# A change to a kernel

A Trainium2 kernel in raw Bass. Each change is traced through the code before it is run; then its result is given, and at the end why.

## The inputs

From the reference program:

~~~python
D_MODEL = 1024
BATCH = 1
SEQ = 512
DEPTH = 2
ATT_WIDTH = D_MODEL // 2
ATT_DIM = 64
ATT_HEADS = ATT_WIDTH // ATT_DIM
ATT_KV_HEADS = 2
KV_WIDTH = ATT_KV_HEADS * ATT_DIM
ROPE_DIM = ATT_DIM // 4
ROPE_THETA = 500000.0
CMP_BLOCK = 32
CMP_STRIDE = 16
SEL_BLOCK = 64
SEL_TOPK = 16
WINDOW = 512
Q_BLOCK = 128
FORCE_BONUS = 1.0e4
M_WIDTH = D_MODEL - ATT_WIDTH
M_HEADS = 4
M_DIM = M_WIDTH // M_HEADS
M_CHUNK = 64
M_CONV = 4
D_FF = ((8 * D_MODEL // 3 + 127) // 128) * 128
FFN_CONV = 3
RMS_EPS = 1e-6
IN_SIZES = (ATT_WIDTH, KV_WIDTH, KV_WIDTH, KV_WIDTH, KV_WIDTH, KV_WIDTH, KV_WIDTH,
            3 * ATT_HEADS, 2 * M_WIDTH, M_WIDTH, 2 * M_HEADS, M_WIDTH)
IN_COLS = sum(IN_SIZES)
kernel_name = 'hybrid_nsa_mlstm_convffn_adaln'
_drawn_inputs = setup_inputs
def setup_inputs(seed: int = 0) -> dict:
    key = jax.random.key(seed)
    ks = jax.random.split(key, 24)
    n = jax.random.normal
    L_ = DEPTH
    x = n(ks[0], (BATCH, SEQ, D_MODEL), jnp.float32)
    c = n(ks[1], (BATCH, D_MODEL), jnp.float32)
    offset = jax.random.randint(ks[2], (BATCH, 1), 0, 4096, dtype=jnp.int32)
    positions = offset + jnp.arange(SEQ, dtype=jnp.int32)[None, :]
    f_bias = jnp.linspace(3.0, 6.0, M_HEADS, dtype=jnp.float32)[None, :] + 0.1 * n(ks[3], (L_, M_HEADS))
    i_bias = 0.1 * n(ks[4], (L_, M_HEADS))
    return {
        'x': x,
        'c': c,
        'positions': positions,
        'norm1_g': 1.0 + 0.05 * n(ks[5], (L_, D_MODEL)),
        'norm2_g': 1.0 + 0.05 * n(ks[6], (L_, D_MODEL)),
        'ada_w': n(ks[7], (L_, D_MODEL, 6 * D_MODEL)) * (0.5 * D_MODEL ** -0.5),
        'ada_b': 0.02 * n(ks[8], (L_, 6 * D_MODEL)),
        'w_in': n(ks[9], (L_, D_MODEL, IN_COLS)) * D_MODEL ** -0.5,
        'cmp_pos': 0.1 * n(ks[10], (L_, 2, CMP_BLOCK, ATT_DIM)),
        'cmp_w1': n(ks[11], (L_, 2, CMP_BLOCK * ATT_DIM, ATT_DIM)) * (CMP_BLOCK * ATT_DIM) ** -0.5,
        'cmp_w2': n(ks[12], (L_, 2, ATT_DIM, ATT_DIM)) * ATT_DIM ** -0.5,
        'att_norm_g': 1.0 + 0.05 * n(ks[13], (L_, ATT_WIDTH)),
        'm_conv_w': n(ks[14], (L_, M_CONV, 2 * M_WIDTH)) * M_CONV ** -0.5,
        'm_conv_b': 0.02 * n(ks[15], (L_, 2 * M_WIDTH)),
        'm_gate_b': jnp.concatenate([i_bias, f_bias], axis=-1),
        'm_norm_g': 1.0 + 0.05 * n(ks[16], (L_, M_WIDTH)),
        'w_out': n(ks[17], (L_, D_MODEL, D_MODEL)) * D_MODEL ** -0.5,
        'ffn_up': n(ks[18], (L_, D_MODEL, 2 * D_FF)) * D_MODEL ** -0.5,
        'ffn_conv_w': n(ks[19], (L_, FFN_CONV, D_FF)) * FFN_CONV ** -0.5,
        'ffn_conv_b': 0.02 * n(ks[20], (L_, D_FF)),
        'ffn_down': n(ks[21], (L_, D_FF, D_MODEL)) * D_FF ** -0.5,
        'final_g': 1.0 + 0.05 * n(ks[22], (D_MODEL,)),
    }
def setup_inputs(seed=0):
    import zlib
    import numpy as np
    out = dict(_drawn_inputs(seed))
    spreads = {}
    factors = {'norm2_g': 2.8, 'att_norm_g': 3.295, 'm_conv_b': 8.0, 'm_norm_g': 3.756, 'ffn_conv_b': 8.0}
    for name, (base, spread) in spreads.items():
        noise = np.random.default_rng([zlib.crc32(name.encode()), seed]).standard_normal(out[name].shape)
        drawn = base * np.exp(spread * noise) if base else spread * noise
        out[name] = __import__('jax').numpy.asarray(drawn.astype(out[name].dtype))
    for name, factor in factors.items():
        out[name] = (out[name] * factor).astype(out[name].dtype)
    return out
~~~

## The kernel

This version passes the check below. Parts that the changes do not touch are left out, as marked.

~~~python
from contextlib import ExitStack
import numpy as np
import concourse.bass as bass
from concourse import mybir
dt = mybir.dt
F32, F32R, BF16 = dt.float32, dt.float32r, dt.bfloat16
ALU = mybir.AluOpType
ACT = mybir.ActivationFunctionType
AX = mybir.AxisListType
P = 128
D = 1024
T = 512
# ... lines 13 to 17 left out
NH, DH, NG = 8, 64, 2
R = NH // NG
MH, MD = 4, 128
# ... lines 21 to 31 left out
PARS = [("ada_b", 48), ("norm1_g", KD), ("norm2_g", KD), ("m_conv_w", 4 * KD), ("cmp_pos", CB),
        ("ffn_conv_b", KF), ("m_conv_b", KD), ("ffn_conv_w", 3 * KF), ("att_norm_g", KD // 2),
        ("m_norm_g", KD // 2)]
AB, N1, N2, MW, CP, FB, MB, FW, MG = (sum(n for _, n in PARS[:i]) for i in range(9))
NPAR = sum(n for _, n in PARS)
U_QKV, U_MV, U_MO, U_MQK, U_OUT, U_UP, U_DOWN, UNITS = 0, 6, 8, 10, 14, 18, 40, 52
SLOT = 2048
RAW, HI = 3, 2
AUNITS = 24
ARING = 4
EARLY = 8
DOWN_K = [(0, 8), (8, 15), (15, 22)]
# ... lines 44 to 49 stand in the diff
T_BANK = (4, 5, 7, 6)
NW = NH * TT
BH = 2
NB = NH // BH
BW = BH * TT
W_OFF = [0, 512, 896, 1152]
W_ALL = 1280
NEXT_AT = {20: 0, 21: 1, 22: 2, 23: 3, 24: 4, 26: 5, 28: 6, 30: 7}
def slot_of(u):
    return (u + (u >= U_DOWN)) % RAW
def slot_need(u):
    before = [v for v in range(u) if slot_of(v) == slot_of(u)]
    return before[-1] + 1 if before else max(v for v in range(UNITS) if slot_of(v) == slot_of(u)) - UNITS + 1
def build(nc, x, c, positions, norm1_g, norm2_g, ada_w, ada_b, w_in, cmp_pos, cmp_w1, cmp_w2,
          att_norm_g, m_conv_w, m_conv_b, m_gate_b, m_norm_g, w_out, ffn_up, ffn_conv_w,
          ffn_conv_b, ffn_down, final_g, out):
    ctx = ExitStack()
    with ctx:
        cursor = [16512]
        def place(name, shape, dtype=F32, at=None):
            size = int(np.prod(shape[1:])) * (2 if dtype == BF16 else 4)
            if at is None:
                at = cursor[0]
# ... lines 73 to 79 stand in the diff
        h_lo = place("h_lo", [P, KD, T], F32R)
        raw_at = cursor[0]
        w_raw = place("w_raw", [P, RAW, SLOT])
        w_lo = place("w_lo", [P, RAW, SLOT], F32R, at=raw_at)
        w_hi = place("w_hi", [P, HI, SLOT], F32R)
        sq = place("sq", [P, T])
        diag = place("diag", [P, TT, P], at=cursor[0] - 4 * T)
        hm_at = cursor[0]
        hm = place("hm", [P, 3, T])
# ... lines 89 to 95 stand in the diff
        ones = place("ones", [P, P])
        eps = place("eps", [P, 1])
        ms = place("ms", [P, TT])
        root = place("root", [P, TT])
        tiny = place("tiny", [P, 1])
        par_all = place("par_all", [P, 4, P])
        par = place("par", [P, NPAR])
        cact = place("cact", [P, KD])
        mod = place("mod", [P, 48])
        am = place("am", [P, 2, KD])
        cos = place("cos", [P, TT, 2, HALF])
        sin = place("sin", [P, TT, 2, HALF])
        cmask = place("cmask", [P, TT, NCP])
        gate_b = place("gate_b", [MH, L, 2])
        ada_at = cursor[0]
        a_raw = place("a_raw", [P, 2, SLOT])
        union = cursor[0]
        hid_hi = place("hid_hi", [P, KF, T], F32R)
        hid_lo = place("hid_lo", [P, KF, T], F32R)
        end = cursor[0]
# ... lines 116 to 118 left out
            def place(self, name, shape, dtype=F32):
                size = (int(np.prod(shape[1:])) * 4 + 31) // 32 * 32
                t = place(name, shape, dtype, at=self.at)
                self.at += size
                assert self.at <= self.stop, (name, self.at - self.stop)
                return t
        mix = Region(union, end)
        tok_at = mix.at
        tok = mix.place("tok", [P, NJ, TT, P])
        qk = place("qk", [P, NJ, T], F32R, at=tok_at)
        mw = place("mw", [P, 3, T], at=tok_at)
        mws = place("mws", [P, 2, W_ALL], at=tok_at + 3 * T * 4)
        v_sw = mix.place("v_sw", [P, TT, 2, NG, DH + 1])
        v_m = mix.place("v_m", [P, TT, MH, MD + 1])
        mixt_at = mix.at
        mixt = mix.place("mixt", [P, TT, D])
        a_mix = place("a_mix", [P, 2, SLOT], at=mixt_at)
        a_slot = [a_raw[:, 0, :], a_raw[:, 1, :], a_mix[:, 0, :], a_mix[:, 1, :]]
        mqk_at = mix.at
# ... lines 138 to 144 stand in the diff
        pT = place("pT", [P, TT, 2, P], at=late)
        gif = mix.place("gif", [P, TT, NGATE + 2 * MH])
        asum0 = place("asum0", [P, 2, T], at=mixt_at - 8256)
        a_mqk = place("a_mqk", [P, 2, SLOT], at=mqk_at)
        a_tok = place("a_tok", [P, 2, SLOT], at=tok_at + 16384)
        a_early = a_slot + [a[:, i, :] for a in (a_mqk, a_tok) for i in range(2)]
        xtok = place("xtok", [P, TT, D], at=tok_at)
        otok = place("otok", [P, TT, D], at=mixt_at)
        prow = place("prow", [P, 4, P], at=late)
        pos_i = place("pos_i", [P, TT], dt.int32, at=late + 4096)
        ang = place("ang", [P, TT, HALF], at=late + 4096 + 64)
        angn = place("angn", [P, TT, HALF], at=late + 4096 + 64 + 128)
        posf = place("posf", [P, TT], at=late + 4096 + 64 + 256)
        invf = place("invf", [P, HALF], at=late + 4096 + 64 + 288)
        over = place("over", [P, TT, HALF], at=late + 4096 + 64 + 320)
# ... lines 160 to 166 stand in the diff
        csc = place("csc", [P, TT, NH, NCP], at=hm_at)
        hidk = att.place("hidk", [DH, NG, NCP])
        hidv = att.place("hidv", [DH, NG, 4, NCP])
        kcmp = att.place("kcmp", [P, NG, NCP])
        vcmp = att.place("vcmp", [P, NG, R, DH])
        w2 = att.place("w2", [DH, 2, DH])
        cmx = att.place("cmx", [P, TT, NH])
        csum = att.place("csum", [P, TT, NH])
        nmx = att.place("nmx", [P, NB, TT, BH, 2])
        coef = att.place("coef", [P, 2, TT])
        acol = att.place("acol", [P, 2, TT, MH])
# ... lines 178 to 181 left out
        ffn = Region(ada_at, union)
        fy = ffn.place("fy", [P, 2, T])
        ft = ffn.place("ft", [P, 2, T])
        psum = ctx.enter_context(nc.psum_tensor("psum", [P, 8, T], F32))
# ... lines 186 to 217 left out
        s_qm0, s_qm = sem("s_qm0"), sem("s_qm")
# ... lines 219 to 261 left out
        for i, tile in enumerate(tiles):
            row = 0
            for name, src in tile:
                loads.append((i, row, src))
                where[name] = i * P + row
                row += src.shape[0]
            assert row <= P
            tile_rows.append(row)
# ... lines 270 to 373 left out
        def _(pool):
            g = nc.gpsimd
            g.memset(ident[:], 0.0)
# ... lines 377 to 379 left out
            g.memset(ones[:], 1.0)
# ... lines 381 to 383 left out
            for m in (ident, identb):
# ... lines 385 to 394 left out
            def low(l, u, i=0):
                pool.wait_ge(s_hi, l * UNITS + i * BODY + (u + 1))
                g.tensor_tensor(w_lo[:, slot_of(u), :], w_raw[:, slot_of(u), :],
                                w_hi[:, u % HI, :].bitcast(F32), ALU.subtract).then_inc(s_lo, 1)
            def low_part(l, u, n):
                pool.wait_ge(s_hi, l * UNITS + u + 1)
                g.tensor_tensor(w_lo[:, slot_of(u), 0:n], w_raw[:, slot_of(u), 0:n],
                                w_hi[:, u % HI, 0:n].bitcast(F32), ALU.subtract).then_inc(s_lo, 1)
            def square(first, norm, c8):
                pool.wait_ge(s_xu, first + c8 + 1)
                if c8 == 0:
                    pool.wait_ge(s_ss, norm)
                    g.tensor_tensor(hm[:, 2, :], xT[:, 0, :], xT[:, 0, :], ALU.mult)
                else:
                    g.tensor_tensor(sq[:], xT[:, c8, :], xT[:, c8, :], ALU.mult)
# ... lines 410 to 414 left out
                    pool.drain()
            for c8 in range(KD - 2):
                square(0, 0, c8)
            with pool.Fori(0, L) as l:
                low(l, 0)
                pool.wait_ge(s_ss, 2 * l + 1)
                low(l, 1)
                g.memset(v_sw[:, :, :, :, DH:DH + 1], 1.0)
                g.memset(v_m[:, :, :, MD:MD + 1], 1.0)
                pool.drain().then_inc(s_vone, 1)
                for u in range(2, 16):
                    if u == U_OUT + 1:
                        unit_used(pool, l, U_OUT - 1)
                        for h in range(BH, NH):
                            q = qk[0:DH, h, :].bitcast(F32)
                            g.tensor_tensor(qm[0:DH, h, :], q, ones[0:DH, 0:1].broadcast_to([DH, T]), ALU.mult)\
                                .then_inc(s_qm, 1)
                    if u in (4, 5):
                        low_part(l, u, 4 * 288)
                    else:
                        low(l, u)
                for h in range(NH):
                    pool.wait_ge(s_gated, l * NH + h + 1)
                    o3 = mixt[:, :, h * DH:(h + 1) * DH]
                    for br in range(2):
                        g.tensor_tensor(o3, o3, t12[:, h % 2, br], ALU.add)
                        if br == 0:
                            pool.drain()
                    pool.drain()
                    if h >= 1:
                        pool.wait_ge(s_asq, l * NH + h)
                    g.tensor_tensor(sqb[:], o3, o3, ALU.mult).then_inc(s_comb, 1)
# ... lines 447 to 453 left out
                def hidden_low(l, f, i, idx):
                    pool.wait_ge(s_fhi, l * KF + i * BODY + (f + 1))
                    g.tensor_tensor(hid_lo[:, bass.ds(idx, 1), :], ft[:, f % 2:f % 2 + 1, :],
                                    hid_hi[:, bass.ds(idx, 1), :].bitcast(F32), ALU.subtract)\
# ... lines 458 to 478 left out
        def _(act):
            s = nc.scalar
            act.dma_start(pos_i[:], positions[0].rearrange("(t p) -> p t", p=P),
                          allow_slow_non_contiguous=True).then_inc(s_pos, 16)
            for i, row, src in sorted(loads, key=lambda x: -x[0]):
                act.dma_start(prow[row:row + src.shape[0], i, :], src).then_inc(s_par, 16)
            def rope_tables():
                act.wait_ge(s_ang, 1)
                for i in range(2):
                    s.activation(sin[:, :, i, :], ang[:], ACT.Sin)
                act.wait_ge(s_ang, 2)
                for i in range(2):
# ... lines 491 to 497 stand in the diff
                    if late is not None and i == 0:
                        act.wait_ge(s_ag, late)
                    if i == 0:
                        act.wait_ge(s_ss, norm)
                    s.activation(hm[:, i, :], xT[:, KD - 2 + i, :], ACT.Square).then_inc(s_sql, 1)
                s.activation(tiny[:], eps[:], ACT.Sqrt)
            def high(l, u, i=0, n=SLOT):
                r = slot_of(u)
                before = sum(slot_of(v) == r for v in range(u))
                per = sum(slot_of(v) == r for v in range(UNITS))
                act.wait_ge(s_w[r], l * (32 * per) + i * (32 * BODY // RAW) + 32 * (before + 1))
                act.wait_ge(s_used, l * UNITS + i * BODY + (u - 1 + CREDIT))
                s.activation(w_hi[:, u % HI, 0:n], w_raw[:, r, 0:n], ACT.Copy).then_inc(s_hi, 1)
# ... lines 511 to 529 left out
            for c8 in range(KD):
                act.wait_ge(s_xT, c8 + 1)
                s.activation(xT[:, c8, :], bank[c8 % 6], ACT.Copy).then_inc(s_xu, 1)
            last_squares(0, 0)
            with act.Fori(0, L) as l:
# ... lines 535 to 544 left out
                def high_of(j, scale):
                    act.wait_ge(s_tp, l * NJ + (j - J_K + 4 if j >= J_K else j + 8) + 1)
                    b = T_BANK[(j - J_K + 4 if j >= J_K else j + 8) % 4]
                    s.activation(qk[:, j, :], bank[b], ACT.Copy, scale=scale).then_inc(s_thi, 1)
# ... lines 549 to 553 left out
                for u in range(U_OUT):
# ... lines 555 to 561 left out
                    if u == U_MV + 1:
                        for t in range(TT):
                            projected(act, l, 3, t)
                            s.activation(v_m[:, t, :, 0:MD], bank[t].rearrange("p (h d) -> p h d", h=MH), ACT.Copy)\
                                .then_inc(s_mvev, 1)
                    if u == U_MQK + 3:
                        act.wait_ge(s_col, l + 1)
                        cols = bank[6][:, 0:2 * TT * MH].rearrange("p (i t h) -> p i t h", i=2, t=TT)
                        s.activation(acol[:, 0], cols[:, 0], ACT.Copy)
                        s.activation(acol[:, 1], cols[:, 1], ACT.Exp, scale=-1.0).then_inc(s_acol, 1)
                    if u < U_OUT - 1:
                        high(l, u + 2, n=width(u + 2))
                    if u == 1:
                        for t in range(TT):
                            projected(act, l, 0, t)
                            s.activation(tok[:, 0:NH, t, :].rearrange("p h (s d) -> p h s d", s=2),
                                         bank[t].rearrange("p (h s d) -> p h s d", h=NH, s=1)
                                         .broadcast_to([P, NH, 2, DH]), ACT.Copy).then_inc(s_qev, 1)
                    if u >= U_MQK:
                        unit_used(act, l, u)
                        if u == U_OUT - 1:
                            s.activation(qm[0:DH, 0:BH, :], qk[0:DH, 0:BH, :].bitcast(F32), ACT.Copy)\
                                .then_inc(s_qm0, 1)
                        for c8 in (2 * (u - U_MQK), 2 * (u - U_MQK) + 1):
                            conv_first(c8)
                            if c8 >= MH:
                                s.activation(craw[c8 - MH], bank[c8 % 4], ACT.Copy).then_inc(s_craw, 1)
                    if u == U_MQK:
                        act.wait_ge(s_hid, l + 1)
                        hid_ps = bank[4][0:DH, 0:4 * NCP].rearrange("p (i g n) -> p i g n", i=2, g=NG)
                        s.activation(hidk[:, :, 0:NC], hid_ps[:, 0, :, 0:NC], ACT.Silu)
                        for gr in range(NG):
                            last = s.activation(hidv[:, gr, :, 0:NC],
                                                hid_ps[:, 1, gr:gr + 1, 0:NC].broadcast_to([DH, 4, NC]), ACT.Silu)
                        last.then_inc(s_hids, 1)
                    if u == U_MQK + 1:
                        for c8 in (0, 1):
                            conv_silu(c8)
                        act.wait_ge(s_ib, l + 1)
                        s.activation(fe[:], fe[:], ACT.Exp, scale=-1.0)
                        act.drain()
                        s.activation(fe[:], fe[:], ACT.Ln, bias=ones[0:MH, 0:1]).then_inc(s_ln, 1)
                        for t in range(TT):
                            act.wait_ge(s_csub, l * TT + t + 1)
                            s.activation(csc[:, t], csc[:, t], ACT.Exp).then_inc(s_cexp, 1)
                def max_rows(b):
                    act.wait_ge(s_nr, l * NB + b + 1)
                    s.activation(qm[DH:DH + 2, BH * b:BH * (b + 1), :], psum[DH:DH + 2, 6:6 + BH, :], ACT.Copy)\
                        .then_inc(s_nrow, 1)
                max_rows(0)
                def evacuate(h):
                    act.wait_ge(s_PV, l * NW + TT * h + TT)
                    if h:
                        act.wait_ge(s_oT, l * NH + h)
                    s.activation(ot[:], psum[0:DH + 1, 4:6, :], ACT.Copy).then_inc(s_oev, 1)
                for z in range(NW):
                    if z % TT == 1 and z > TT:
                        evacuate(z // TT - 1)
                    if z % BW == BW - 1 and z < NW - 1:
                        max_rows(z // BW + 1)
                    if z == 2:
# ... lines 623 to 633 left out
                def mixer_high(c8):
                    act.wait_ge(s_mT, l * KD + c8 + 1)
                    s.activation(h_hi[:, c8, :], bank[c8 % 4], ACT.Copy,
# ... lines 637 to 671 left out
                def hidden_step(l, f, i, idx):
# ... lines 673 to 680 left out
                    s.activation(hid_hi[:, bass.ds(idx, 1), :], ft[:, f % 2:f % 2 + 1, :], ACT.Copy)\
# ... lines 682 to 693 left out
            for c8 in range(KD):
                act.wait_ge(s_yT, c8 + 1)
                s.activation(otok[:, :, c8 * P:(c8 + 1) * P],
                             bank[c8 % 4].rearrange("p (t n) -> p t n", t=TT), ACT.Copy).then_inc(s_yev, 1)
        @block.vector
        def _(dve):
# ... lines 700 to 709 left out
            v.tensor_tensor(ang[:], posf[:].unsqueeze(2).broadcast_to([P, TT, HALF]),
                            invf[:].unsqueeze(1).broadcast_to([P, TT, HALF]), ALU.mult)
            dve.drain()
            MAGIC = 12582912.0
            v.tensor_scalar(angn[:], ang[:], float(1 / (2 * np.pi)), MAGIC, ALU.mult, ALU.add)
            dve.drain()
            v.tensor_scalar(angn[:], angn[:], MAGIC, None, ALU.subtract)
            for step in (C1, C2, C3):
                dve.drain()
                v.scalar_tensor_tensor(out=ang[:], in0=angn[:], scalar=-step, in1=ang[:], op0=ALU.mult, op1=ALU.add)
# ... lines 720 to 723 left out
            v.tensor_scalar(over[:], angn[:], PI, -float(2 * np.pi), ALU.is_gt, ALU.mult)
# ... lines 725 to 733 left out
            def rstd(n):
# ... lines 735 to 740 left out
                v.tensor_tensor(diag[:], ident[:].unsqueeze(1).broadcast_to([P, TT, P]),
                                ms[:].unsqueeze(2).broadcast_to([P, TT, P]), ALU.mult).then_inc(s_dg, 1)
                dve.wait_ge(s_rb, n + 1)
            def norm(l, n, chunks, which):
                rstd(n)
                shift = (0, 24)[which]
                for c8 in range(KD + 1):
                    if c8 < KD:
                        if c8 >= 3:
                            dve.wait_ge(s_hlo, chunks + c8 - 2)
                        v.scalar_tensor_tensor(out=hm[:, c8 % 3, :], in0=xT[:, c8, :],
                                               scalar=am[:, which, c8:c8 + 1], in1=bank[7],
                                               op0=ALU.mult, op1=ALU.mult).then_inc(s_hm, 1)
                    if c8 >= 1:
                        b = c8 - 1
                        dve.wait_ge(s_hhi, chunks + b + 1)
                        v.scalar_tensor_tensor(out=h_lo[:, b, :], in0=hm[:, b % 3, :],
                                               scalar=mod[:, shift + b:shift + b + 1],
                                               in1=h_hi[:, b, :].bitcast(F32),
                                               op0=ALU.add, op1=ALU.subtract).then_inc(s_hlo, 1)
            def x_update(l, gate, ada=None):
                for q in range(4):
# ... lines 763 to 766 left out
                    for e in range(2):
                        c8 = 2 * q + e
                        ps = (pair((q + 2) % 3) if gate == 16 else pair((q + 1) % 3))[e]
                        v.scalar_tensor_tensor(out=xT[:, c8, :], in0=ps, scalar=mod[:, gate + c8:gate + c8 + 1],
                                               in1=xT[:, c8, :], op0=ALU.mult, op1=ALU.add).then_inc(s_xu, 1)
            def multiply(j, src, sums):
                cols, dst = src.rearrange("p (k n) -> p k n", k=KD // 2), sums[:, j // 2 % 2, :]
                for kk in range(KD // 2):
                    k = j % 2 * (KD // 2) + kk
                    if k == 0:
                        last = v.tensor_scalar(dst, cols[:, kk, :], cact[:, k:k + 1], None, ALU.mult)
                    else:
                        last = v.scalar_tensor_tensor(out=dst, in0=cols[:, kk, :], scalar=cact[:, k:k + 1], in1=dst,
                                                      op0=ALU.mult, op1=ALU.add)
# ... lines 781 to 803 left out
            with dve.Fori(0, L) as l:
# ... lines 805 to 813 left out
                v.scalar_tensor_tensor(out=am[:, 0, :], in0=mod[:, 8:16], scalar=1.0, in1=par[:, N1:N1 + KD],
                                       op0=ALU.add, op1=ALU.mult)
                dve.drain().then_inc(s_mod, 1)
                norm(l, 2 * l, 2 * KD * l, 0)
                def doubled(j, t, src):
                    return v.tensor_copy(tok[:, j:j + NG, t, :].rearrange("p g (s d) -> p g s d", s=2),
                                         src.rearrange("p (g s d) -> p g s d", g=NG, s=1)
                                         .broadcast_to([P, NG, 2, DH]))
                for j in range(EARLY, 16):
                    ada(l, j)
                for i in range(TT, 3 * TT):
# ... lines 825 to 829 left out
                    ps = bank[i % PB]
                    if group == 1:
                        doubled(J_X, t, ps[:, 0:128])
                        doubled(J_X + 2, t, ps[:, 128:256])
                        doubled(J_K, t, ps[:, 256:384])
                        last = v.tensor_copy(v_sw[:, t, 0, :, 0:DH],
                                             ps[:, 384:512].rearrange("p (g d) -> p g d", g=NG))
                    else:
                        doubled(J_K + 2, t, ps[:, 0:128])
                        v.tensor_copy(v_sw[:, t, 1, :, 0:DH], ps[:, 128:256].rearrange("p (g d) -> p g d", g=NG))
                        last = v.tensor_copy(gif[:, t, :], ps[:, 256:288])
# ... lines 841 to 846 left out
                cosb, sinb = (m[:].rearrange("p t s d -> p (t s) d").unsqueeze(1)
                              .broadcast_to([P, 14, 2 * TT, HALF]) for m in (cos, sin))
                v.tensor_tensor(rt[:, 0], x1, sinb, ALU.mult)
                v.tensor_tensor(rt[:, 1], x2, sinb, ALU.mult)
                dve.drain()
                v.tensor_tensor(x1, x1, cosb, ALU.mult)
                v.tensor_tensor(x2, x2, cosb, ALU.mult)
                dve.drain()
                v.tensor_tensor(x1, x1, rt[:, 1], ALU.subtract)
                v.tensor_tensor(x2, x2, rt[:, 0], ALU.add)
                dve.drain().then_inc(s_rope, 1)
                for j in range(18, AUNITS):
                    ada(l, j)
# ... lines 860 to 865 stand in the diff
                v.scalar_tensor_tensor(out=am[:, 1, :], in0=mod[:, 32:40], scalar=1.0, in1=par[:, N2:N2 + KD],
                                       op0=ALU.add, op1=ALU.mult)
                dve.drain().then_inc(s_mod, 1)
                dve.wait_ge(s_ift, l + 1)
                v.tensor_scalar(ib[:], bank[5][0:MH, :], gate_b[:, bass.ds(l, 1), 0:1].rearrange("h a b -> h (a b)"),
                                None, ALU.add)
                v.tensor_scalar(fb[:], bank[7][0:MH, :], gate_b[:, bass.ds(l, 1), 1:2].rearrange("h a b -> h (a b)"),
                                None, ALU.add)
                dve.drain()
                v.scalar_tensor_tensor(out=fe[:], in0=fb[:], scalar=-1.0, in1=fb[:], op0=ALU.mult, op1=ALU.max)
                dve.drain().then_inc(s_ib, 1)
                for n in range(4):
                    dve.wait_ge(s_tp, l * NJ + n + 1)
                    for half in range(2):
                        p0, p1 = half * DH, (half + 1) * DH
                        src = bank[T_BANK[n]][p0:p1, :].rearrange("p (n c s) -> p n c s", s=2, c=CS // 2)
                        for ab in range(2):
                            col = CP + n // 2 * CS + ab * (CS // 2)
                            last = v.tensor_tensor(
                                xab[p0:p1, n, ab, :].rearrange("p (n c) -> p n c", c=CS // 2), src[:, :, :, half],
                                par[p0:p1, col:col + CS // 2].unsqueeze(1).broadcast_to([DH, NCP, CS // 2]),
                                ALU.add)
                    last.then_inc(s_tev, 1)
                for n in range(4):
                    dve.wait_ge(s_thi, l * (NJ - 4) + n + 1)
# ... lines 891 to 897 stand in the diff
                    low = qk[DH:P, h, :]
                    v.scalar_tensor_tensor(out=low, in0=bank[T_BANK[h % 4]][DH:P, :], scalar=DH ** -0.5,
                                           in1=low.bitcast(F32), op0=ALU.mult, op1=ALU.subtract).then_inc(s_tev, 1)
                def conv_rest(c0):
                    for k in (2, 1, 0):
                        sh = MC - 1 - k
                        for c8 in (c0, c0 + 1):
                            if k == 2 and c0 >= MH:
                                dve.wait_ge(s_craw, l * MH + c8 - MH + 1)
                            elif k == 2:
                                dve.wait_ge(s_cv1, l * 2 * MH + c8 + 1)
                            last = v.scalar_tensor_tensor(
                                out=mqk[:, c8, sh:T], in0=(bank[c8 % 4] if c0 < MH else craw[c8 - MH])[:, 0:T - sh],
                                scalar=par[:, MW + k * KD + c8:MW + k * KD + c8 + 1], in1=mqk[:, c8, sh:T],
                                op0=ALU.mult, op1=ALU.add)
# ... lines 913 to 924 left out
                for t in range(TT):
                    dve.wait_ge(s_cS, l * TT + t + 1)
                    v.tensor_tensor(csc[:, t], bank[4 + t][:, 0:NH * NCP].rearrange("p (h n) -> p h n", h=NH),
                                    cmask[:, t, :].unsqueeze(1).broadcast_to([P, NH, NCP]), ALU.add)
# ... lines 929 to 933 left out
                for t in range(TT):
                    v.tensor_tensor(csc[:, t], csc[:, t], cmx[:, t, :].unsqueeze(2).broadcast_to([P, NH, NCP]),
                                    ALU.subtract).then_inc(s_csub, 1)
                conv_rest(2)
                dve.wait_ge(s_ln, l + 1)
                one = ones[0:MH, 0:1].broadcast_to([MH, T])
                v.scalar_tensor_tensor(out=fb[:], in0=fb[:], scalar=0.0, in1=fe[:], op0=ALU.min, op1=ALU.subtract)
                dve.drain()
                v.tensor_tensor_scan(brow[:], one, fb[:], 0.0, ALU.mult, ALU.add)
                dve.drain()
                v.tensor_tensor(ib[:], ib[:], brow[:], ALU.subtract)
                dve.drain()
# ... lines 946 to 955 stand in the diff
                dve.drain()
                v.tensor_scalar(csum[:], csum[:], TINY, None, ALU.max)
                dve.drain()
                v.reciprocal(csum[:], csum[:])
                dve.drain()
                dve.wait_ge(s_gat, l + 1)
                gates = gat[:].rearrange("p t (h b) -> p t h b", b=3)
                v.tensor_tensor(csum[:], csum[:], gates[:, :, :, 0], ALU.mult)
                dve.drain()
                for i in range(2):
                    dve.wait_ge(s_cT, l * TT + 2 * i + 2)
                    v.tensor_copy(pT[:, 2 * i:2 * i + 2].rearrange("p t g q -> p (t g q)"), bank[4 + i])\
                        .then_inc(s_cTev, 1)
                for t in range(TT):
                    dve.wait_ge(s_cO, l * TT + t + 1)
                    v.tensor_tensor(mixt[:, t, 0:T].rearrange("p (h d) -> p h d", h=NH),
                                    bank[C_BANK[t]].rearrange("p (h d) -> p h d", h=NH),
                                    csum[:, t, :].unsqueeze(2).broadcast_to([P, NH, DH]), ALU.mult)\
                        .then_inc(s_cev, 1)
                def maxima(w):
# ... lines 976 to 978 left out
                    v.tensor_reduce(out=nmx[:, h // BH, t, h % BH, :], in_=psum[:, b:b + 2, 0:n],
# ... lines 980 to 982 left out
                def gated(h):
                    dve.wait_ge(s_oT, l * NH + h + 1)
                    ps = psum[:, 6:8, 0:TT * (DH + 1)].rearrange("p b (t d) -> p b t d", t=TT)
                    v.reciprocal(coef[:], ps[:, :, :, DH])
                    dve.drain()
                    v.tensor_tensor(coef[:], coef[:], gates[:, :, h, 1:3].rearrange("p t b -> p b t"), ALU.mult)
# ... lines 989 to 991 left out
                    v.tensor_tensor(t12[:, h % 2], ps[:, :, :, 0:DH],
                                    coef[:].unsqueeze(3).broadcast_to([P, 2, TT, DH]), ALU.mult)\
# ... lines 994 to 1006 left out
                def mixer_low(c8):
                    dve.wait_ge(s_mhi, l * KD + c8 + 1)
                    v.scalar_tensor_tensor(out=h_lo[:, c8, :], in0=bank[c8 % 4],
                                           scalar=par[:, MG + c8:MG + c8 + 1], in1=h_hi[:, c8, :].bitcast(F32),
                                           op0=ALU.mult, op1=ALU.subtract).then_inc(s_mlo, 1)
                def head_out(h):
                    for e in range(2):
                        dve.wait_ge(s_mO, l * 8 + 2 * h + e + 1)
                        ps = bank[6 + e][:, 0:2 * (MD + 1)].rearrange("p (t d) -> p t d", t=2)
                        v.scalar_tensor_tensor(out=den[:, e, :], in0=ps[:, :, MD], scalar=-1.0,
                                               in1=acol[:, 1, 2 * e:2 * e + 2, h], op0=ALU.mult, op1=ALU.max)
                        dve.drain()
                        v.tensor_tensor(den[:, e, :], ps[:, :, MD], den[:, e, :], ALU.max)
# ... lines 1020 to 1022 left out
                        for i in range(2):
                            t = 2 * e + i
                            last = v.scalar_tensor_tensor(
                                out=mixt[:, t, T + h * MD:T + (h + 1) * MD], in0=ps[:, i, 0:MD],
                                scalar=den[:, e, i:i + 1], in1=mixt[:, t, T + h * MD:T + (h + 1) * MD],
                                op0=ALU.mult, op1=ALU.mult)
                        last.then_inc(s_mev, 1)
                for h in range(MH):
                    for j in range(TT):
# ... lines 1032 to 1035 left out
                        v.scalar_tensor_tensor(out=mws[:, h % 2, W_OFF[j]:W_OFF[j] + n],
                                               in0=pair(z % 3)[0][:, 0:n], scalar=MSCALE, in1=mw[:, z % 3, 0:n],
                                               op0=ALU.mult, op1=ALU.mult).then_inc(s_mWS, 1)
# ... lines 1039 to 1045 left out
                    if h == 1:
# ... lines 1047 to 1049 left out
                        for t in range(TT):
                            o3 = mixt[:, t, 0:T].rearrange("p (h d) -> p h d", h=NH)
                            last = v.tensor_tensor(o3, o3, ssq2[:, t, 0:NH].unsqueeze(2).broadcast_to([P, NH, DH]),
                                                   ALU.mult)
# ... lines 1054 to 1060 left out
                for h in range(MH):
                    o3 = mixt[:, :, T + h * MD:T + (h + 1) * MD]
                    v.tensor_tensor(o3, o3, ssq2[:, :, NH + h:NH + h + 1].broadcast_to([P, TT, MD]), ALU.mult)\
# ... lines 1064 to 1068 left out
                def hidden_step(l, f, i, idx):
# ... lines 1070 to 1072 left out
                    v.scalar_tensor_tensor(out=y[:, 1:T], in0=a_ps[:, 0:T - 1],
                                           scalar=par[:, bass.ds(idx + FW + KF, 1)], in1=y[:, 1:T],
                                           op0=ALU.mult, op1=ALU.add)
                    dve.drain()
                    v.scalar_tensor_tensor(out=y[:, 2:T], in0=a_ps[:, 0:T - 2],
                                           scalar=par[:, bass.ds(idx + FW, 1)], in1=y[:, 2:T],
                                           op0=ALU.mult, op1=ALU.add).then_inc(s_y2, 1)
                    dve.wait_ge(s_z, l * KF + i * BODY + (f + 1))
                    dve.wait_ge(s_flo, l * KF + i * BODY + (f - 1 + CREDIT))
                    v.tensor_tensor(ft[:, f % 2, :], v_ps, y, ALU.mult).then_inc(s_fv, 1)
# ... lines 1083 to 1090 left out
            for c8 in range(KD):
                if c8 >= 3:
                    dve.wait_ge(s_yT, c8 - 2)
                v.scalar_tensor_tensor(out=hm[:, c8 % 3, :], in0=xT[:, c8, :],
                                       scalar=par_all[:, FROW // P, FROW % P + c8:FROW % P + c8 + 1], in1=bank[7],
                                       op0=ALU.mult, op1=ALU.mult).then_inc(s_fin, 1)
        @block.tensor
        def _(pe):
# ... lines 1099 to 1102 left out
            for i in range(4):
                n = tile_rows[i]
                last = nc.tensor.transpose(bank[7][:, i * P:i * P + n], prow[0:n, i, :], ident[0:n, 0:n])
            last.then_inc(s_prT, 1)
            pe.wait_ge(s_x, 16 * TT)
            for c8 in range(KD):
                if c8 >= 6:
                    pe.wait_ge(s_xu, c8 - 5)
                for t in range(TT):
                    last = nc.tensor.transpose(bank[c8 % 6][:, t * P:(t + 1) * P],
                                               xtok[:, t, c8 * P:(c8 + 1) * P], ident[:])
                last.then_inc(s_xT, 1)
            def ada_sums(l, g, src=asum):
                pe.wait_ge(s_asum, l * (AUNITS // 2) + g + 1)
                for i in range(4):
                    at = 4 * (g % (AUNITS // 2)) + i
                    last = m(bank[6][:, at:at + 1], src[:, g % 2, i * P:(i + 1) * P], ones[:, 0:1],
                             start=True, stop=True)
                last.then_inc(s_ag, 1)
            def sum_squares(n):
                pe.wait_ge(s_sqa, n + 1)
                for i, src in enumerate((2, 0, 1)):
                    if i:
                        pe.wait_ge(s_sql, 2 * n + i)
                    for t in range(TT):
                        last = m(bank[7][:, i * TT + t:i * TT + t + 1], hm[:, src, t * P:(t + 1) * P], ones[:, 0:1],
                                 start=True, stop=True)
                last.then_inc(s_ss, 1)
            def spread(n):
                pe.wait_ge(s_dg, n + 1)
                m(bank[7], ones[:], diag[:].rearrange("p t q -> p (t q)"), start=True, stop=True).then_inc(s_rb, 1)
            def three(ps, l_hi, l_lo, r_hi, r_lo, first, last):
                m(ps, l_hi, r_hi, start=first, stop=False)
                m(ps, l_hi, r_lo, start=False, stop=False)
                return m(ps, l_lo, r_hi, start=False, stop=last)
# ... lines 1138 to 1200 left out
            with pe.Fori(0, L) as l:
# ... lines 1202 to 1211 left out
                def transpose_chunk(n):
                    j = (J_X + n, J_K + n - 4, n - 8, n - 8)[n // 4]
# ... lines 1214 to 1221 left out
                    for t in range(TT):
                        last = nc.tensor.transpose(bank[T_BANK[n % 4]][:, t * P:(t + 1) * P], tok[:, j, t, :],
                                                   ident[:])
                    last.then_inc(s_tp, 1)
                def gate_rows():
                    pe.wait_ge(s_pev, l * 2 * TT + 2 * TT)
                    for i, b in enumerate((5, 7)):
                        for t in range(TT):
                            last = nc.tensor.transpose(bank[b][0:MH, t * P:(t + 1) * P],
                                                       gif[:, t, NGATE + i * MH:NGATE + (i + 1) * MH], ident[:])
# ... lines 1232 to 1252 left out
                def compressed_scores(t):
                    if t == 0:
                        pe.wait_ge(s_cmpev, l + 1)
                    for h in range(NH):
                        last = m(bank[4 + t][:, h * NCP:(h + 1) * NCP], qk[:, h, t * P:(t + 1) * P].bitcast(F32),
                                 kcmp[:, h // R, :], start=True, stop=True)
                    last.then_inc(s_cS, 1)
                def compressed_transposes(t):
                    pe.wait_ge(s_cexp, l * TT + TT)
                    for g in range(NG):
                        at = (t % 2) * 256 + g * P
                        last = nc.tensor.transpose(bank[4 + t // 2][:, at:at + P],
                                                   csc[:, t, g * R:(g + 1) * R, :].rearrange("p r n -> p (r n)"),
                                                   ident[:])
# ... lines 1267 to 1273 left out
                def gate_columns():
                    pe.wait_ge(s_rows, l + 1)
                    pe.wait_ge(s_cev, l * TT + 1)
                    for i, rows in enumerate((ib, mrow)):
                        for t in range(TT):
                            last = m(bank[6][:, i * 16 + t * MH:i * 16 + (t + 1) * MH],
                                     rows[:, t * P:(t + 1) * P], ident[0:MH, 0:MH], start=True, stop=True)
                    last.then_inc(s_col, 1)
                def scores(w, after_head=None):
# ... lines 1283 to 1295 left out
                    for br in range(2):
                        ps = bank[b + br]
                        m(ps[:, 0:n], qk[:, h, t * P:(t + 1) * P], qk[:, J_K + 2 * br + h // R, 0:n],
                          start=True, stop=False)
                        last = m(ps[:, t * P:n], identb[:], tri[:], start=False, stop=True)
                    last.then_inc(s_S, 1)
                def max_rows(b):
                    pe.wait_ge(s_nm, l * NW + (b + 1) * BW)
                    for h in range(BH):
                        for t in range(TT):
                            last = m(bank[6 + h][DH:DH + 2, t * P:(t + 1) * P], nmx[:, b, t, h, :], ident[:],
# ... lines 1307 to 1358 left out
                def key_scores(z):
                    h, kb = z // TT, z % TT
                    n, g = (TT - kb) * P, h // R
                    keys = slice(kb * P, (kb + 1) * P)
                    if z == 0:
                        pe.wait_ge(s_craw, l * MH + MH)
                    if z % BW == 0:
                        pe.wait_ge(s_nrow, l * NB + z // BW + 1)
                    if z == 0:
                        pe.wait_ge(s_qm0, l + 1)
                    elif kb == 0 and h >= BH:
                        pe.wait_ge(s_qm, l * (NH - BH) + h - BH + 1)
                    if z >= 2:
                        pe.wait_ge(s_exp, l * NW + z - 1)
                    for br in range(2):
# ... lines 1374 to 1380 stand in the diff
                def values(z):
                    h, kb = z // TT, z % TT
                    pe.wait_ge(s_exp, l * NW + z + 1)
                    if kb == 0:
                        if h == 0:
                            pe.wait_ge(s_nm, l * NW + BW)
                        else:
                            pe.wait_ge(s_oev, l * NH + h)
                    for br in range(2):
                        last = m(bank[4 + br][0:DH + 1, kb * P:T], v_sw[:, kb, br, h // R, :],
                                 pt[:, z % 2, br, 0:(TT - kb) * P], start=(kb == 0), stop=(kb == TT - 1),
                                 skip_group_check=True)
                    last.then_inc(s_PV, 1)
                def outputs(h):
# ... lines 1395 to 1402 left out
                    for br in range(2):
                        for t in range(TT):
                            last = nc.tensor.transpose(bank[6 + br][:, t * (DH + 1):(t + 1) * (DH + 1)],
                                                       ot[:, br, t * P:(t + 1) * P], ident[0:DH + 1, 0:DH + 1])
# ... lines 1407 to 1417 left out
                        scores(w, z // TT - 1 if z > TT and z % TT == 1 else None)
                    if z // BW + 1 < NB and z % BW == TT + 1:
                        pe.wait_ge(s_gated, l * NH + z // TT)
                        max_rows(z // BW + 1)
                    values(z)
                    if z % TT == 0 and z:
                        outputs(z // TT - 1)
                def sources(z):
                    h, j = z // TT, z % TT
                    n = (TT - j) * P
                    if z >= 3:
# ... lines 1429 to 1437 stand in the diff
                    for t in range(TT):
                        e = t // 2
                        if t % 2 == 0:
                            if h >= 1:
                                pe.wait_ge(s_mev, l * 8 + 2 * (h - 1) + e + 1)
                        for j in range(t + 1):
                            at = W_OFF[j] + (t - j) * P
                            last = m(bank[6 + e][:, (t % 2) * (MD + 1):(t % 2 + 1) * (MD + 1)],
                                     mws[:, h % 2, at:at + P], v_m[:, j, h, :], start=(j == 0), stop=(j == t))
                        if t % 2:
                            last.then_inc(s_mO, 1)
# ... lines 1449 to 1458 left out
                def mixed_chunk(c8):
# ... lines 1460 to 1462 left out
                    for t in range(TT):
                        last = nc.tensor.transpose(bank[c8 % 4][:, t * P:(t + 1) * P],
                                                   mixt[:, t, c8 * P:(c8 + 1) * P], ident[:])
# ... lines 1466 to 1518 left out
            for c8 in range(KD):
# ... lines 1520 to 1522 left out
                for t in range(TT):
                    last = nc.tensor.transpose(bank[c8 % 4][:, t * P:(t + 1) * P],
                                               hm[:, c8 % 3, t * P:(t + 1) * P], ident[:])
# ... lines 1526 to 1542 left out
~~~

## The check

Each version is built for the chip and then run in the instruction-level simulator with its race detector on. The run must end, and the outputs must be finite and agree with the reference within bounds. A version can fail by a data race, a semaphore race, a deadlock, NaN or inf, wrong values, a read of memory that it has not written, or a refusal by the build. The simulator fills memory that was never written with NaN and refuses most reads of bytes that still belong to an earlier tile.

## Change 1, to the kernel above

~~~diff
--- before.py
+++ after.py
@@ -44,6 +44,7 @@
 BODY = 6
 LOOPED = KF // BODY * BODY
 CREDIT = 2
+LOW = 32
 PB = 6
 NJ = 16
 J_K, J_X = 8, 12
@@ -73,7 +74,7 @@
                 cursor[0] += (size + 31) // 32 * 32
             return nc.alloc_sbuf_tensor_at(name, shape, dtype, offset=at)
         xT = place("xT", [P, KD, T])
-        qm = place("qm", [DH + 2, NH, T], F32R, at=cursor[0])
+        qm = place("qm", [P, NH, T], F32R, at=cursor[0])
         h_hi = place("h_hi", [P, KD, T], F32R)
         ot = place("ot", [DH + 1, 2, T], at=cursor[0])
         late_craw = place("late_craw", [P, 2, T], at=cursor[0] + 2 * 4 * T)
@@ -89,7 +90,7 @@
         asum = place("asum", [P, 2, T], at=hm_at)
         craw = [sq[:], hm[:, 2, :], late_craw[:, 0, :], late_craw[:, 1, :]]
         ident = place("ident", [P, P])
-        identr = place("identr", [MH, P], F32R)
+        pick = place("pick", [P, MH], F32R)
         identb = place("identb", [P, P], BF16)
         tri = place("tri", [P, P], BF16)
         triT = place("triT", [P, P], BF16)
@@ -138,7 +139,7 @@
         mqk = mix.place("mqk", [P, 2 * MH, T])
         xab = place("xab", [P, 4, 2, CS // 2 * NCP], at=mqk_at)
         w1 = place("w1", [P, 2, CB // 2, DH], at=mqk_at + 8192)
-        a_hi = mix.place("a_hi", [MH, T], F32R)
+        arow = mix.place("arow", [P, T], F32R)
         late = mix.at
         pt = mix.place("pt", [P, 2, 2, T])
         rt = place("rt", [P, 2, 14, 2 * TT, HALF], at=late)
@@ -160,7 +161,6 @@
         att = Region(ada_at, union)
         ib, fb, fe, brow = (att.place(n, [MH, T]) for n in ("ib", "fb", "fe", "brow"))
         mrow = fe
-        a_lo = place("a_lo", [MH, T], F32R, at=ada_at + 3 * 4 * T)
         t12 = place("t12", [P, 2, 2, TT, DH], at=ada_at)
         sqb = place("sqb", [P, TT, DH], at=ada_at + 4096)
         gat = att.place("gat", [P, TT, NGATE])
@@ -491,7 +491,9 @@
                     last = s.activation(cos[:, :, i, :], angn[:], ACT.Sin)
                 last.then_inc(s_sin, 1)
                 act.wait_ge(s_const, 1)
-                s.activation(identr[:], ident[0:MH, :], ACT.Copy)
+                s.activation(pick[:], ident[:, 0:MH], ACT.Copy)
+                act.drain()
+                s.activation(pick[LOW:LOW + MH, :], ident[LOW:LOW + MH, LOW:LOW + MH], ACT.Copy)
             def last_squares(first, norm, late=None):
                 for i in range(2):
                     act.wait_ge(s_xu, first + KD - 1 + i)
@@ -860,6 +862,7 @@
                 dve.wait_ge(s_ag, l * (AUNITS // 2) + AUNITS // 2)
                 v.tensor_tensor(mod[:, 16:48], bank[6][:, 16:48], par[:, AB + 16:AB + 48], ALU.add)
                 v.memset(hidk[:], 0.0)
+                v.memset(arow[:], 0.0)
                 v.memset(hidv[:], 0.0)
                 v.memset(vcmp[:], 0.0)
                 dve.drain()
@@ -891,7 +894,7 @@
                     v.tensor_tensor(qk[0:DH, J_X + n, :], bank[T_BANK[n]][0:DH, :], qk[0:DH, J_K + n, :].bitcast(F32),
                                     ALU.subtract)
                     row = DH + n // NG
-                    v.tensor_copy(qk[DH:DH + 2, J_X + n, :], ident[DH:DH + 2, row:row + 1].broadcast_to([2, T]))\
+                    v.tensor_copy(qk[DH:P, J_X + n, :], ident[DH:P, row:row + 1].broadcast_to([DH, T]))\
                         .then_inc(s_tev, 1)
                 for h in range(NH):
                     dve.wait_ge(s_thi, l * (NJ - 4) + 4 + h + 1)
@@ -946,10 +949,10 @@
                 v.tensor_tensor_scan(fb[:], one, ib[:], -3.0e38, ALU.mult, ALU.max)
                 dve.drain()
                 v.tensor_tensor(mrow[:], brow[:], fb[:], ALU.add)
-                v.tensor_scalar(a_hi[:], fb[:], -1.0, None, ALU.mult)
-                dve.drain()
-                v.scalar_tensor_tensor(out=a_lo[:], in0=fb[:], scalar=-1.0, in1=a_hi[:].bitcast(F32),
-                                       op0=ALU.mult, op1=ALU.subtract)
+                v.tensor_scalar(arow[0:MH, :], fb[:], -1.0, None, ALU.mult)
+                dve.drain()
+                v.scalar_tensor_tensor(out=arow[LOW:LOW + MH, :], in0=fb[:], scalar=-1.0,
+                                       in1=arow[0:MH, :].bitcast(F32), op0=ALU.mult, op1=ALU.subtract)
                 dve.drain().then_inc(s_rows, 1)
                 dve.wait_ge(s_cexp, l * TT + TT)
                 v.tensor_reduce(out=csum[:], in_=csc[:], axis=AX.X, op=ALU.add)
@@ -1374,7 +1377,7 @@
                         ps = bank[2 * (z % 2) + br]
                         q = qk[:, h, kb * P:T]
                         m(ps[:, 0:n], qk[:, J_K + 2 * br + g, keys], q, start=True, stop=False)
-                        m(ps[:, 0:n], qk[0:DH + 2, J_X + 2 * br + g, keys], qm[:, h, kb * P:T],
+                        m(ps[:, 0:n], qk[:, J_X + 2 * br + g, keys], qm[:, h, kb * P:T],
                           start=False, stop=False)
                         last = m(ps[:, 0:P], identb[:], triT[:], start=False, stop=True)
                     last.then_inc(s_ST, 1)
@@ -1429,9 +1432,7 @@
                         pe.wait_ge(s_mWS, l * 16 + z - 2)
                     ps, bc = pair(z % 3)
                     m(ps[:, 0:n], mqk[:, MH + h, j * P:(j + 1) * P], mqk[:, h, j * P:T], start=True, stop=True)
-                    for i, part in enumerate((a_hi, a_lo)):
-                        m(bc[:, 0:n], identr[0:MH, h:h + 1].broadcast_to([MH, P]), part[:, j * P:T],
-                          start=(i == 0), stop=False)
+                    m(bc[:, 0:n], pick[:, h:h + 1].broadcast_to([P, P]), arow[:, j * P:T], start=True, stop=False)
                     m(bc[:, 0:P], identb[:], triT[:], start=False, stop=True).then_inc(s_mS, 1)
                 def head_values(h):
                     pe.wait_ge(s_mWS, l * 16 + 4 * h + 4)
~~~

### Trace

**Step 1. The hunks.**
- `LOW = 32` is added.
- `qm` grows from `[DH + 2, NH, T]` to `[P, NH, T]`, at the same address.
- `identr` `[MH, P]` becomes `pick` `[P, MH]`, F32R.
- `a_hi` `[MH, T]` becomes `arow` `[P, T]`, F32R, in `mix`.
- `a_lo`, which lay at `ada_at + 3*4*T`, is gone.
- ACT fills `pick` with two copies and a drain between them.
- DVE adds `v.memset(arow[:], 0.0)`.
- The one-hot rows in `qk[.., J_X + n, :]` grow from partitions 64-65 to 64-127.
- The `arow` writes go to partitions 0-3 and 32-35.
- The second key-score matmul contracts over 128 partitions instead of 66.
- The two matmuls into `bc` become one.

**Step 2. Space.** Tensor size is per partition, so `qm` still takes 8*512*4 = 16384 bytes at a fixed `at`. `h_hi` has `KD` = 8 chunks and takes the same 16384, so `qm` ends where `h_hi` ends. `arow` takes 2048 bytes, as `a_hi` did. `pick` takes 16 bytes, padded to 32, in place of 512. The total shrinks.

**Step 3. Who writes `qm` partitions 66-127?** The writers are ACT `qm[0:DH, 0:BH, :]`, Pool `qm[0:DH, h, :]` for h = 2..7, and ACT `qm[DH:DH + 2, ...]`. None reaches partition 66. The new read `qm[:, h, kb * P:T]` therefore takes whatever bytes are there. `qm` is placed at `cursor[0]` just before `h_hi` takes that same address, so those bytes are `h_hi[66:128, h, :]`. They were written in this layer by the norm, before the projections. `ot` and `late_craw` are placed after `h_hi` has advanced the cursor, so they lie in `h_lo` and do not touch these bytes. The data is written and finite, in F32R as well. These are fixed raw allocations with no tile release, so the ownership refusal has no release event to act on here. The content matters only through the other operand.

**Step 4. Is the other operand zero there?** The new copy writes `qk[DH:P, J_X + n, :]` from `ident[DH:P, row:row+1]`, with row = 64 + n // 2.
- n = 0: row 64, partition 64 gets 1 and partitions 65-127 get 0.
- n = 3: row 65, partition 65 gets 1 and the rest 0.

In the matmul, `J_X + 2*br + g` covers n = 0..3, so branch br picks partition 64 + br as before. The other 62 partitions add 0 times a finite number. The source is a 64-partition operand starting at 64, and the output has the same start and F32R dtype.

**Step 5. Does the wider copy hit a live reader?** `qk` shares bytes with `tok`. Chunk `J_X + n` of `tok` is read by transpose n on all 128 partitions. The DVE loop waits `s_thi`, whose increment follows an ACT wait on a later `s_tp`, and PE matmuls complete in program order. Even the old write to partitions 0-63 needed that same read finished. `a_tok` at `tok_at + 16384` holds early weights for layer 0. Its loads and its use come before the layer loop, well before attention. `mw` and `mws` take 6144 + 10240 = 16384 bytes and stop before chunk 8. No live data is overwritten.

**Step 6. Ordering of the wider `qm` read.** Before it, ACT's `h_hi` writes were already consumed by PE in the projections. After it, the next writer is `mixer_high`, which does `act.wait_ge(s_mT, l * KD + c8 + 1)`. That increment comes from a PE transpose issued after the key scores, and partitions 0-65 already needed it. Partitions 66-127 fall under the same wait.

**Step 7. `pick`.** The first copy gives partition p, column h the value `ident[p, h]`: an identity on 0-3 and zero elsewhere, 32-35 included. After `act.drain()`, partitions 32-35 get `ident[32:36, 32:36]`, again an identity. The overlapping write is separated by the drain. `s_const` covers `ident`. The first PE use is deep inside the layer, behind many ACT completions on a strict FIFO queue, such as `s_acol` and `s_exp`. A start at partition 32 with four partitions stays in one quadrant.

**Step 8. `arow` memset: what lies there?** Offsets in `mix` are tok 32768, v_sw 4160, v_m 8256, mixt 16384 and mqk 16384, so `arow` covers 77952 to 80000. `a_mqk`, `xab` and `w1` end at or before 77952, while `rt`, `pT` and `prow` start at `late` = 80000. In `hid_lo`, which starts at 45056, the bytes fall in chunks 16 and 17 of the previous layer. PE reads those in the down projection. DVE's `x_update` consumes that projection's output, and norm, rope and the `s_ag` wait come later still. The previous layer's `bc` matmuls are older again. The memset is ordered on both sides.

**Step 9. Is the memset legal?** It writes a float32r tile on VectorE in SBUF, all 128 partitions. The other memsets printed with known types go to F32 or BF16 tiles. The Trainium skill does not say that float32r is refused for a memset. Zero needs no rounding, and the declared output type is the one the matmul expects. This stays as residual doubt.

**Step 10. The `arow` values.** Partitions 0-3 get -fb rounded to F32R. After a drain, `arow[LOW:LOW + MH, :]` gets -fb minus that value. Both inputs, `fb` and `arow[0:MH]`, start at partition 0, so the two-input quadrant hazard does not arise. The output starts in quadrant 1, which the held-instruction model in the Trainium skill's VectorE page treats as an ordinary case. The memset is separated from these writes by the `dve.drain()` after `vcmp`. `dve.drain().then_inc(s_rows, 1)` publishes them all, and PE waits `s_rows` in `gate_columns`, before the mLSTM `sources`.

**Step 11. The single `bc` matmul.** With h = 2, the stationary operand is 1 on partitions 2 and 34 in every column. The sum is hi + lo for head 2, as the two old matmuls gave. All other partitions multiply `pick`'s zero by the memset's zero or by another head's finite value, so no NaN enters. `start=True` sits on the only first matmul, and the `identb` matmul still follows with `start=False` and `s_mS`. No wait was attached to the removed matmul.

**Step 12. Removed `a_lo`.** It overlaid `brow`; now `brow` simply keeps its value. `mrow` is `fe` and is written from `brow` and `fb` as before. Other uses of `identr` or `a_hi` would sit in lines left out, and none is printed.

**Step 13. Weighing.** No ordering, value or space fault appears. The riskiest new access is the read of `qm` partitions 66-127. It is closed by the `h_hi` bytes written at that address and by the zeros from `ident[DH:P, row:row + 1]`. The remaining doubts are a refusal of the float32r memset and an objection to the aliased read. The forecast is a pass.

Verdict before the run: it passes the check (chance of passing: 80 in 100).

### Result

The version was refused by the build.

~~~text
AssertionError: memset: ap has dtype dt.float32r, which MEMSET cannot write (the compiler back end fails NEFF generation with NCC_IXCG864, an ISA check); memset a float32 bitcast of the access pattern instead, ap.bitcast(dt.float32), which fills it with the constant's float32 bits (a float32r matmul truncates the low 12 mantissa bits of whatever the tile holds)
  line 1541, in kernel: build(nc, *args, out)
  line 700, in build: @block.vector
  line 865, in _: v.memset(arow[:], 0.0)
~~~

## Trying a fix

The message refuses a MEMSET whose output access pattern has dtype `dt.float32r`. Line 865 is `v.memset(arow[:], 0.0)`, added by the change; lines 700 and 1541 only lead to it, through the `@block.vector` decorator and the call of `build`. The fault starts at `arow = mix.place("arow", [P, T], F32R)`: `arow[:]` carries that type into the memset. Step 9 raised this possibility but left it as a doubt and forecast a pass. The zeros themselves are needed, since the single `bc` matmul reads all 128 partitions and the later writes fill only 0-3 and 32-35. A repair can write the same bytes through a float32 view at the memset alone; declaring `arow` F32 would also alter its rounding writes and the matmul. The other printed memset targets, `hidk`, `hidv`, `vcmp`, `v_sw`, `v_m`, `ident` and `ones`, are placed as F32.

~~~diff
--- before.py
+++ after.py
@@ -863,5 +863,5 @@
                 v.tensor_tensor(mod[:, 16:48], bank[6][:, 16:48], par[:, AB + 16:AB + 48], ALU.add)
                 v.memset(hidk[:], 0.0)
-                v.memset(arow[:], 0.0)
+                v.memset(arow[:].bitcast(F32), 0.0)
                 v.memset(hidv[:], 0.0)
                 v.memset(vcmp[:], 0.0)
~~~

The float32 view has the same address, shape and 4-byte elements, and zero has the same bits in both types, so the memset becomes writable without changing space, counts or order. The later writes to `arow` and the matmul keep float32r. The build stopped before the tensor block, so a refusal or race at the wider `qm` read or the single `bc` matmul may still be hidden; the trace's ordering and zero rows argue against one. Chance of passing: 86 in 100.

The patched version read memory that it had not written, or went out of bounds.

~~~text
RuntimeError: Attempt to read data for sbuf tensor qm_50 (id: 7) accessed memory that's potentially conflicting with
  - h_hi_51 (line 75, 
~~~

### A second try, on top of the first

The memset refusal is gone, and a second fault that it hid now shows. The cut message refuses a read through `qm_50` of bytes that conflict with `h_hi_51`. `qm` and `h_hi` are placed at one address, and the norm fills `h_hi`. The writes through `qm` cover only partitions 0-63 and 64-65, but the change's matmul reads `qm[:, h, kb * P:T]`, so 66-127 still belong to `h_hi`. Step 3 saw the alias and wrongly took finite bytes there as enough; zero weights do not excuse the read. A repair must write these partitions through `qm` after the last projection and before `s_qm0`. The place beside the first `qm` copy follows `unit_used(act, l, u)`; narrowing the matmul would undo the 128-partition contraction. `arow` and `pick` are filled whole.

~~~diff
--- before.py
+++ after.py
@@ -583,4 +583,7 @@
                         unit_used(act, l, u)
                         if u == U_OUT - 1:
+                            s.activation(qm[DH:P, :, :],
+                                         ident[DH:P, 0:1].unsqueeze(1).broadcast_to([P - DH, NH, T]), ACT.Copy)
+                            act.drain()
                             s.activation(qm[0:DH, 0:BH, :], qk[0:DH, 0:BH, :].bitcast(F32), ACT.Copy)\
                                 .then_inc(s_qm0, 1)
~~~

Column 0 of `ident` is zero on partitions 64-127, so every head's tail becomes zero through `qm` in each layer. The drain completes the fill before `s_qm0` and before `max_rows` rewrites 64-65. Pool writes only 0-63, and its use of the same unit's wait supports the `h_hi` reads being finished. No count changes. The remaining risks are the doubly broadcast source and another fault later in the layer. Chance of passing: 85 in 100.

The patched version passed the check.

The run confirms the float32 view and the zero fill of `qm` together, under the check only; the patched version was not run on a chip. Both refusals are cured for the check, and the 128-partition contraction stays. The cost is one more ACT write and a drain ahead of `s_qm0`. No run tested the drain alone, so its need is not proven. The body of `unit_used` stands in lines left out, so the printed code does not show that the fill follows the last read of `h_hi`; that rests on the run with the race detector. The second try's "before `s_qm0`" is stricter than needed: `key_scores(0)` also waits for `s_nrow`, which ACT raises later, in `max_rows(0)`. No other printed place needs the same mend.

## Why change 1 failed

Two rules decide the case. By the build's message, MEMSET cannot write a float32r operand, whatever its address or value. The old kernel needed no memset: `a_hi` and `a_lo` were only `[MH, T]` and were written whole.

By the second run, the simulator refuses a matmul's read through one tensor of bytes that were last written through another placed over them. That holds although the allocations are raw, without a release, and although the bytes are finite and meet zero weights. The old matmul read `qm` only on `0:DH + 2`, which had all been written through `qm`. In arithmetic the stale bytes would have added zero, so this second objection concerns ownership and not a product.

The float32 view stores the bits of float32 zero, whose low 12 mantissa bits are already zero, so the truncation named in the message loses nothing.

On a chip. The build refuses this version, so no program exists and nothing reaches a chip.

The trace in hindsight. Step 9 went wrong. It stopped at the exact call and asked the right question, then answered it by finding no prohibition and by noting that the type "is the one the matmul expects". The second concerns the reader of the tile, so neither shows that MEMSET may write the dtype. Its remark that the printed memsets go to "F32 or BF16 tiles" is unsupported as to BF16: every printed target other than `arow` is F32, and no memset of a BF16 tile is printed. The F32R tiles `qk`, `w_hi` and `h_hi` are filled by copies, activations or arithmetic. Step 13 kept the doubt and still forecast a pass.

Step 3 went wrong as well. It found that no write through `qm` reaches partitions 66-127, then wrote that "the ownership refusal has no release event to act on here". The second run refused that very read. Step 13 called it closed by the `h_hi` bytes and the zeros, which settles the value and not the ownership.

The sums hold on recount: `arow` does cover 77952 to 80000 of `mix`, and it overlaps chunks 16 and 17 of `hid_lo`. The patched version ran to the end with the race detector on, which bears out steps 8, 10 and 11 on the order and values of `arow`.

To carry over. When a change adds a memset, check the declared dtype of its target: the builder refuses MEMSET on a float32r access pattern, and a `.bitcast(F32)` view is the form its message accepts. When a change widens a read of an overlaid tensor, check that every byte it reads was last written through that same tensor: finite bytes left by another tensor and zero weights do not satisfy the simulator.
